# A change to a kernel

A Trainium2 kernel in Tile. Each change is traced through the code before it is run; then its result is given, and at the end why.

## The inputs

From the reference program:

~~~python
D_MODEL = 1024
BATCH = 1
SEQ = 256
DEPTH = 2
DN_HEADS = 4
DN_DK = 128
DN_DV = 128
DN_CONV = 4
DN_CHUNK = 64
DN_WIDTH = DN_HEADS * DN_DV
POOL_WINDOWS = (2, 4, 8, 16)
POOL_GROUP = 128
POOL_WIDTH = POOL_GROUP * len(POOL_WINDOWS)
SA_HEADS = 4
SA_HEAD_DIM = 128
SA_WIDTH = SA_HEADS * SA_HEAD_DIM
IDX_HEADS = 4
IDX_DIM = 64
TOPK_MAX = 256
Q_BLOCK = 128
ROPE_THETA = 10000.0
NORM_EPS = 1e-6
N_BRANCH = 3
BRANCH_WIDTH = 512
SPLIT_SIZES = (DN_WIDTH, DN_WIDTH, DN_WIDTH, DN_WIDTH, DN_HEADS, DN_HEADS,
               POOL_WIDTH, POOL_WIDTH,
               SA_WIDTH, SA_WIDTH, SA_WIDTH, SA_WIDTH, IDX_HEADS * IDX_DIM, IDX_DIM, IDX_HEADS,
               N_BRANCH * D_MODEL)
IN_WIDTH = sum(SPLIT_SIZES)
HEAD_DIM = 64
H_SB = 4
H_FOX = 4
H_MLA = 4
H_DIL = 4
N_HEADS_OUT = H_SB + H_FOX + H_MLA + H_DIL
D_MIX = N_HEADS_OUT * HEAD_DIM
MLA_Q_LORA = 256
MLA_KV_LORA = 128
MLA_NOPE = 64
MLA_ROPE = 32
MLA_V = HEAD_DIM
N_BR = len(DIL_BRANCHES)
N_GROUPS = 4
def setup_inputs(seed=0):
    out = dict(first_inputs(seed))
    for name, value in second_inputs(seed + 1).items():
        if name != "x":
            out[name + "_2"] = value
    return out
def setup_inputs(seed=0):
    import zlib
    import numpy as np
    out = dict(_drawn_inputs(seed))
    spreads = {}
    factors = {'gate_b': 7.077,
     'dn_onorm': 4.514,
     'q_norm': 8.0,
     'k_norm': 8.0,
     'b_forget_2': 8.0,
     'g_cq_2': 8.0,
     'g_ckv_2': 8.0,
     'g_head_2': 5.798,
     'b_group_2': 8.0,
     'b_expert_2': 6.697}
    for name, (base, spread) in spreads.items():
        noise = np.random.default_rng([zlib.crc32(name.encode()), seed]).standard_normal(out[name].shape)
        drawn = base * np.exp(spread * noise) if base else spread * noise
        out[name] = jnp.asarray(drawn.astype(out[name].dtype))
    for name, factor in factors.items():
        out[name] = (out[name] * factor).astype(out[name].dtype)
    return out
~~~

## The kernel

This version passes the check below. Parts that the changes do not touch are left out, as marked.

~~~python
import math
from contextlib import ExitStack, contextmanager
import numpy as np
import concourse.bass as bass
import concourse.tile as tile
from concourse import mybir
F32 = mybir.dt.float32
F32R = mybir.dt.float32r
BF16 = mybir.dt.bfloat16
I32 = mybir.dt.int32
AF = mybir.ActivationFunctionType
OP = mybir.AluOpType
AX = mybir.AxisListType
PSUM = bass.MemoryType.PSUM
T = 256
D = 1024
DEPTH = 2
NEG = -1.0e30
MARK = -3.0e38
SLOTS = 64
NE = 16
ALPHA = (2.0 * DEPTH) ** 0.25
THETA = 10000.0
TOPK = 64
MAGIC = 1597463007.0
RING = 5
OUT_ORDER = (0, 1, 4, 5, 2, 3, 6, 7)
ONE = dict(w4=14, w4s=2, w2=4, w2n=16, w2s=1, w1=14, w1s=3, hi=3, lo=3, pd=4, p=2, pn=2)
TWO = dict(w4=11, w4b=5, w2=4, w2a=5, w2b=5, w1=2, w1a=6, w1b=4, w1o=16, hi=3, lo=3, pd=2, p=1, pa=2, pb=3)
MOE = dict(w4=11, w2=6, w1=6, w=19, p=8)
def _rope(half):
    j = np.arange(half, dtype=np.float32)
    inv = (np.float32(THETA) ** (-(j / np.float32(half)))).astype(np.float32)
    ang = np.arange(T, dtype=np.float32)[:, None] * inv[None, :]
    c, s = np.cos(ang), np.sin(ang)
    lay = lambda a: a.reshape(2, 128, 2 * half).transpose(1, 0, 2).reshape(128, 4 * half)
    return lay(np.concatenate([c, c], 1)), lay(np.concatenate([-s, s], 1))
def _consts():
# ... lines 39 to 59 left out
    for s in (1, 2, 4, 8, 16, 32, 64):
        b["mt%d" % s] = ((i[:, None] // (2 * s) == i[None, :] // (2 * s)) & (i[:, None] // s % 2 == 0)
                         & (i[None, :] // s % 2 == 1)) * 1.0
    b["identb"] = np.eye(128)
    b["causal"] = np.where(i[None, :] <= i[:, None], 0.0, NEG)
    b["causal01"] = (i[None, :] <= i[:, None]) * 1.0
    b["sb_t"] = np.where(i[:, None] < i[None, :], 0.0, NEG)
# ... lines 67 to 76 left out
        cnt = np.minimum(t + 1, w).astype(np.float32)
# ... lines 78 to 81 left out
    for src, off, lst, dt in ((f, fo, fl, np.float32), (b, bo, bl, ml_dtypes.bfloat16)):
# ... lines 83 to 91 left out
_FO, _FC, _BO, _BC, _BANDA, _BANDB = _consts()
_PV = {}
_W1 = {}
_W2 = {}
def _lay_t(w):
    k, n = w.shape
    return list(w.reshape(k // 128, 128, n // 128, 128).transpose(2, 1, 0, 3).reshape(n // 128, 128, k))
def _lay_n(w, kk):
    k, n = w.shape
    c = w.reshape(k // 128, 128, n).transpose(1, 0, 2)
    return [c[:, i:i + kk].reshape(128, -1) for i in range(0, k // 128, kk)]
def _pieces(groups, index):
    out = []
    for name, ps in groups:
        index[name] = (len(out), [p.shape[1] for p in ps])
        for p in ps:
            if p.shape[1] < 1024:
                p = np.concatenate([p, np.zeros((128, 1024 - p.shape[1]), p.dtype)], 1)
            out.append(p)
    return np.stack(out)
def _first_pieces(start, n):
    widths = {i0 + j: w for i0, ws in _W1.values() for j, w in enumerate(ws)}
    return [(i, widths[i]) for i in range(start, start + n)]
def arrays(inputs):
    cols = []
    def add(name, a):
        a = np.asarray(a).reshape(-1, 128)
        _PV[name] = (sum(c.shape[0] for c in cols), a.shape[0])
        cols.append(a)
# ... lines 121 to 125 left out
    pv = np.ascontiguousarray(np.concatenate(cols, 0).T)
# ... lines 127 to 130 left out
    rv = np.ascontiguousarray(np.concatenate(rows))[None, :]
    wr = np.concatenate([inputs["w_group_2"], inputs["w_expert_2"]], axis=2)
    wr = np.ascontiguousarray(wr.reshape(DEPTH, 8, 128, 20).transpose(0, 2, 1, 3))
# ... lines 134 to 166 left out
class K:
    def __init__(self, tc, ctx, I, out, stop=None):
        self.tc, self.nc, self.I, self.out, self.stop = tc, tc.nc, I, out, stop
        nc = tc.nc
        pool = lambda name, bufs, **k: ctx.enter_context(tc.tile_pool(name=name, bufs=bufs, **k))
        self.cp = pool("const", 1)
        self.xp = pool("xp", 1)
        self.sm = pool("small", 2)
        self.ring = pool("ring", RING)
        ld = nc.sync.dma_start
        const = lambda name, n, dt=F32: self.cp.tile([128, n], dt, name=name)
        self.x = self.xp.tile([128, 2, D], F32, name="x")
        xin = I["x"][0].rearrange("(b p) d -> p b d", p=128)
        nf, nb, npv, nr = _FC.shape[1], _BC.shape[1], I["pv"].shape[1], I["rv"].shape[1]
        fc, bc, pv, rv = const("fc", nf), const("bc", nb, BF16), const("pv", npv), const("rv", nr)
        self.wr = self.cp.tile([128, DEPTH, 8, 20], F32, name="wr")
        self.early, self.loads, self.bufs = [], 0, ONE
        early = lambda n: self.early.extend(
            self.load(I["p1"][0, i, :, :w], w) for i, w in _first_pieces(len(self.early), n))
        for tb in range(2):
# ... lines 187 to 192 left out
        ld(rv, bass.AP(tensor=I["rv"].tensor, offset=I["rv"].offset, ap=[[0, 128], [1, nr]]))
# ... lines 194 to 198 left out
        self.pv = {k: pv[:, o:o + n] for k, (o, n) in _PV.items()}
        self.rv = []
# ... lines 201 to 206 left out
    def phase(self, name, bufs):
        with self.tc.tile_pool(name=name, bufs=1, reuse_waits="tile") as self.wp, \
                self.tc.tile_pool(name=name + "p", bufs=1, space=PSUM, reuse_waits="tile") as self.pp:
            self.bufs, self.sub, self.loads = bufs, "", 0
            yield
    def _t(self, tag, n, name, shape, dt):
        tag = tag + self.sub if tag + self.sub in self.bufs else tag
        t = self.wp.tile([128, n], dt, name=name, tag=tag, bufs=self.bufs[tag])
        if len(shape) < 2:
            return t
        t = t[:, :math.prod(shape)]
        letters = "abcd"[:len(shape)]
        return t.rearrange("p (%s) -> p %s" % (" ".join(letters), " ".join(letters)),
                           **dict(zip(letters[:-1], shape[:-1])))
    def w4(self, name, *shape, dt=F32):
        return self._t("w4", 1024, name, shape, dt)
    def w2(self, name, *shape, dt=F32):
        return self._t("w2", 512, name, shape, dt)
    def w1(self, name, *shape, dt=F32):
        return self._t("w1", 256, name, shape, dt)
    def big(self, name, n, dt=F32):
        ts = [self.w4(name, 4, T, dt=dt) for _ in range((n + 3) // 4)]
        return [ts[i // 4][:, i % 4] for i in range(n)]
    def s(self, name, *shape, bufs=2, dt=F32):
        return self.sm.tile([128] + list(shape), dt, name=name, bufs=bufs)
    def junk(self, n):
        return self.sm.tile([128, 256], BF16, name="junk", tag="junk" + self.sub, bufs=2)[:, :n]
    def bank(self, tag=None):
        if tag is None:
            tag = "p" + self.sub if "p" + self.sub in self.bufs else "p"
        return self.pp.tile([128, 512], F32, name=tag, tag=tag, bufs=self.bufs[tag])
    def dbank(self):
        return self.bank("pd")
    def bank4(self):
        return self.bank().rearrange("p (h n) -> p h n", h=4)
    def mm(self, out, lhsT, rhs, start, stop):
        self.nc.tensor.matmul(out, lhsT, rhs, start=start, stop=stop, skip_group_check=True)
    def mm3(self, out, lhsT, rhs, start, stop):
        self.mm(out, lhsT[0], rhs[0], start, False)
        self.mm(out, lhsT[0], rhs[1], False, False)
        self.mm(out, lhsT[1], rhs[0], False, stop)
    def tr(self, out, in_):
        n = in_.shape[0]
        self.nc.tensor.transpose(out, in_, self.c["ident"][:n, :n])
    def load(self, src, n=1024):
        more = self.bufs.get("w", 0)
        if self.loads % (RING + more) < RING:
            t = self.ring.tile([128, 1024], F32, name="w", tag="w")
        else:
            t = self.wp.tile([128, 1024], F32, name="w", tag="w", bufs=more)
        self.loads += 1
        self.nc.sync.dma_start(t[:, :n], src)
        return t[:, :n]
    def split(self, a, hi, lo):
        self.nc.scalar.copy(hi, a)
        self.nc.vector.tensor_tensor(lo, a, hi.bitcast(F32), op=OP.subtract)
    def piece(self, src, n):
        w = self.early.pop(0) if self.early else self.load(src, n)
        hi = self.wp.tile([128, 1024], F32R, name="hi", tag="hi", bufs=self.bufs["hi"])[:, :n]
        lo = self.wp.tile([128, 1024], F32R, name="lo", tag="lo", bufs=self.bufs["hi"])[:, :n]
        self.split(w, hi, lo)
        return hi, lo
    def group(self, blk, l, name):
        i0, ns = (_W1 if blk == 1 else _W2)[name]
        for j, n in enumerate(ns):
            yield self.piece(self.I["p%d" % blk][l, i0 + j, :, :n], n)
    def proj_t(self, blk, l, name, act, use, per=1):
        kk = len(act[0])
        i, ps = 0, None
        for hi, lo in self.group(blk, l, name):
            v = [a.rearrange("p (k n) -> p k n", k=kk) for a in (hi, lo)]
            for j in range(per):
# ... lines 279 to 287 left out
                i += 1
    def proj_n(self, blk, l, name, act, n, use, extra=None):
        kk = len(act[0])
        k, g, ps = 0, 0, None
# ... lines 292 to 309 left out
    def rsqrt(self, dst, a):
        V = self.nc.vector
        sh = list(a.shape)
        t = self.sm.tile(sh, F32, name="rsq_t", tag="rsq_t" + self.sub)
        h = self.sm.tile(sh, F32, name="rsq_h", tag="rsq_h" + self.sub)
        V.tensor_scalar(dst.bitcast(I32), a.bitcast(I32), -0.5, MAGIC, op0=OP.mult, op1=OP.add)
        V.tensor_scalar(h, a, -0.5, None, op0=OP.mult)
        for _ in range(3):
            V.tensor_tensor(t, dst, dst, op=OP.mult)
            V.tensor_tensor(t, t, h, op=OP.mult)
            V.scalar_tensor_tensor(dst, t, 1.5, dst, op0=OP.add, op1=OP.mult)
    def rstd(self, dst, a, scale, eps):
        self.nc.vector.tensor_scalar(a, a, scale, eps, op0=OP.mult, op1=OP.add)
        self.rsqrt(dst, a)
    def softplus(self, dst, src, shape):
        nc = self.nc
        t = self.s("sp", *shape)
        nc.scalar.activation(t, src, AF.Abs)
        nc.scalar.activation(t, t, AF.Exp, scale=-1.0)
        nc.scalar.activation(t, t, AF.Ln, bias=1.0)
        nc.vector.scalar_tensor_tensor(dst, src, 0.0, t, op0=OP.max, op1=OP.add)
    def affine(self, i, dst, ps, scale, bias):
        nc = self.nc
        if i % 2:
# ... lines 334 to 345 left out
    def transposed(self, src, name, scale=None, bias=None, keep=True, table=None):
        full = self.big(name, 8) if keep else None
        hi, lo = self.big(name + "h", 8, F32R), self.big(name + "l", 8, F32R)
        for c in range(8):
            ps = self.bank()[:, :T]
            for tb in range(2):
                self.tr(ps[:, tb * 128:(tb + 1) * 128], src[tb][:, c * 128:(c + 1) * 128])
            col = lambda a: None if a is None else a[:, c:c + 1]
            f = full[c] if keep else self.w1("trf")
            r = self.affine(c, f, ps, col(scale), col(bias))
            if c == 0 and table:
                p = self.nc.scalar.preload_act_table_set(table)
                self.tc.add_manual_dep(p.ins, r.ins.name, mybir.DependencyInfo(
                    mybir.DependencyClass.NoSync, mybir.DependencyReason.DATA), reason="table")
            self.split(f, hi[c], lo[c])
        return full, (hi, lo)
    def rope(self, dst, src, cos, sin, half):
        V = self.nc.vector
        n = src.shape[1]
        bc = lambda a: a[:, None, :].to_broadcast([128, n, a.shape[1]])
        t = self.w2("ropet")[:, :n * 2 * half].rearrange("p (n d) -> p n d", n=n)
        V.tensor_tensor(t[:, :, :half], src[:, :, half:], bc(sin[:, :half]), op=OP.mult)
        V.tensor_tensor(t[:, :, half:], src[:, :, :half], bc(sin[:, half:]), op=OP.mult)
        V.tensor_tensor(dst, src, bc(cos), op=OP.mult)
        return t
    def softmax(self, ps, scale, dst):
        V = self.nc.vector
# ... lines 373 to 393 left out
    def layer1(self, l):
        nc, I, c, b = self.nc, self.I, self.c, self.b
        V, A = nc.vector, nc.scalar
        x = self.x
        pv = {k[:-1]: v for k, v in self.pv.items() if k.endswith(str(l)) and not k[:-1].endswith("_2")}
        rv = self.rv[l]
        bank, bank4, w1, w2, w4, s = self.bank, self.bank4, self.w1, self.w2, self.w4, self.s
        tok = lambda i: slice(i * 128, (i + 1) * 128)
# ... lines 402 to 414 left out
        for tb in range(2):
            A.activation(h[tb], x[:, tb], AF.Square, accum_out=ss[:, tb:tb + 1])
        self.rstd(r, ss, 1.0 / D, 1e-6)
        for tb in range(2):
            V.tensor_scalar(h[tb], x[:, tb], r[:, tb:tb + 1], None, op0=OP.mult)
        _, hT = self.transposed(h, "hT", pv["norm_g"], keep=False)
# ... lines 421 to 441 left out
        def conv(g, i, ps):
            y = z[g][:, i]
            tap = lambda j: cw[:, j * 12 + g * 4 + i:j * 12 + g * 4 + i + 1]
            A.activation(y, ps, AF.Copy, scale=tap(3))
            for j in (2, 1, 0):
                d = 3 - j
                V.scalar_tensor_tensor(y[:, d:], ps[:, :T - d], tap(j), y[:, d:], op0=OP.mult, op1=OP.add)
        def silu2(dst, src, t):
            A.activation(t, src, AF.Tanh, scale=0.5)
            V.scalar_tensor_tensor(dst, t, 1.0, src, op0=OP.add, op1=OP.mult)
# ... lines 452 to 456 left out
        zT = lambda g, h, ch: z[g][:, h, tok(ch)]
        beta, ga, gg, ea, ng = s("beta", 2, 4), s("ga", 2, 4), s("gg", 2, 4), s("ea", 4), s("ng", 2, 4)
        A.activation(beta, ba[:, :, 0:4], AF.Tanh, scale=0.5)
        V.tensor_scalar(beta, beta, 0.5, 0.5, op0=OP.mult, op1=OP.add)
# ... lines 461 to 464 left out
        V.tensor_tensor(ng, gg, bc4(ea), op=OP.mult)
        V.tensor_scalar(gg, ng, -1.0, None, op0=OP.mult)
        self.sub = "n"
        ps = bank()
# ... lines 469 to 477 left out
        self.sub = "n"
        kt = [t4("kt0"), t4("kt1")]
        sq, sk, rq, rk = s("sq", 2, 4), s("sk", 2, 4), s("rq", 2, 4), s("rk", 2, 4)
        for g, dst in ((1, sk), (0, sq)):
# ... lines 482 to 494 left out
        V.tensor_tensor(br, beta, rk, op=OP.mult)
        V.tensor_tensor(tl, tl, rk[:, 0], op=OP.mult)
        V.scalar_tensor_tensor(nkb, eg[:, 1], -1.0, br[:, 1], op0=OP.mult, op1=OP.mult)
        V.tensor_scalar(sv, beta, 0.5, None, op0=OP.mult)
        V.tensor_scalar(rq, rq, 128.0 ** -0.5, None, op0=OP.mult)
        m4 = lambda m: (c if m in c else b)[m][:, None, :].to_broadcast([128, 4, 128])
        LT, AT, TT, TN = [], [], [], []
        for ch in range(2):
# ... lines 503 to 515 left out
            L = t4("L")
# ... lines 517 to 528 left out
            V.tensor_tensor(tn, tn, m4("ident"), op=OP.add)
            V.scalar_tensor_tensor(tt, lt, -1.0, m4("mt1"), op0=OP.mult, op1=OP.mult)
            V.tensor_tensor(tt, tt, m4("ident"), op=OP.add)
# ... lines 532 to 535 left out
        for st in (2, 4, 8, 16, 32, 64):
# ... lines 537 to 563 left out
        ps = bank4()
# ... lines 565 to 567 left out
        ps = bank4()
# ... lines 569 to 571 left out
        ps = bank4()
# ... lines 573 to 575 left out
        ps = bank4()
# ... lines 577 to 580 left out
        ps = bank4()
# ... lines 582 to 585 left out
        on = [t4("on0"), t4("on1")]
# ... lines 587 to 597 left out
        V.tensor_tensor(rq2, rq, rq, op=OP.mult)
        V.tensor_tensor(so, so, rq2, op=OP.mult)
        self.rstd(ro, so, 1.0 / 128, 1e-6)
        V.tensor_tensor(ro, ro, rq, op=OP.mult)
        V.tensor_scalar(ro, ro, 0.5, None, op0=OP.mult)
        for ch in range(2):
            V.tensor_tensor(on[ch], on[ch], ro[:, ch, :, None].to_broadcast([128, 4, 128]), op=OP.mult)
        self.sub = ""
# ... lines 606 to 630 left out
        for qb in range(2):
            S = 128 * (qb + 1)
# ... lines 633 to 675 left out
        def gates(n):
            gt[n] = self.big("gt", 8)
            pt("g%d" % n, lambda j, ps: A.activation(gt[n][j], ps, AF.Tanh, scale=0.5,
                                                     bias=hgb[:, n * 8 + j:n * 8 + j + 1]))
        def branch(n, br, last):
            act = ([br[0][:, j] for j in range(4)], [br[1][:, j] for j in range(4)])
            def use(i, ps):
                if n == 1:
                    V.scalar_tensor_tensor(mg[i], gt[n][i], 1.0, ps, op0=OP.add, op1=OP.mult)
                    return
                t = w1("mt")
                V.scalar_tensor_tensor(t, gt[n][i], 1.0, ps, op0=OP.add, op1=OP.mult)
                V.tensor_tensor(mg[i], mg[i], t, op=OP.add)
                if last:
                    self.split(mg[i], mgs[0][i], mgs[1][i])
            self.proj_t(1, l, "b%d" % n, act, use, per=2)
# ... lines 692 to 697 left out
        for qb in range(2):
# ... lines 699 to 703 left out
            mk = self.sm.tile([128, T], BF16, name=f"mk{qb}")
# ... lines 705 to 708 left out
        self.sub = "s"
        oc = (w4("och", 4, T, dt=F32R), w4("ocl", 4, T, dt=F32R))
        for h in range(4):
            pT = w2("pT")
            pst = bank()
            for qb in range(2):
                S = 128 * (qb + 1)
# ... lines 716 to 730 left out
        self.sub = ""
# ... lines 732 to 744 left out
        branch(0, oa, True)
        def use(hf, tb, ps):
            cs = slice(hf * 512, (hf + 1) * 512)
            V.scalar_tensor_tensor(x[:, tb, cs], ps, 0.5, x[:, tb, cs], op0=OP.mult, op1=OP.add)
        self.proj_n(1, l, "out", mgs, 512, use)
    def layer2(self, l, xT, xs):
        nc, I, c, b = self.nc, self.I, self.c, self.b
        V, A = nc.vector, nc.scalar
        pv = {k[:-3]: v for k, v in self.pv.items() if k.endswith("_2" + str(l))}
        rv = self.rv[l]
        bank, bank4, w1, w2, w4, s = self.bank, self.bank4, self.w1, self.w2, self.w4, self.s
        half = lambda h: slice((h % 2) * 64, (h % 2) * 64 + 64)
        tok = lambda i: slice(i * 128, (i + 1) * 128)
# ... lines 758 to 777 left out
        def heads(scale, logits, nbr=1):
            pts = []
            for j in range(2):
                pt_ = (w4("pt2")[:, :768], w2("pt1")[:, :384]) if nbr == 3 else (w2("pt")[:, :384],)
                at = lambda br: pt_[br // 2][:, (br % 2) * 384:(br % 2) * 384 + 384]
                for qb in range(2):
                    S = 128 * (qb + 1)
# ... lines 785 to 803 left out
        def weigh(g, pts, values):
            parts = []
            for j in range(2):
                lst = []
                for br, p in enumerate(pts[j]):
                    lst.append((values(j, 0, br), p[:, 0:256], 0))
                    lst.append((values(j, 1, br), p[:, 256:384], 128))
                parts.append(lst)
            pv_pair(g, parts)
        def attend(g, scale, logits, values):
            weigh(g, heads(scale, logits), values)
        sbqk = w4("sbqk", 4, T)
        pt("sbqk", lambda i, ps: A.activation(sbqk[:, i], ps, AF.Copy, scale=0.125) if i < 2
           else V.tensor_copy(sbqk[:, i], ps))
        self.sub = "a"
# ... lines 819 to 832 left out
                    V.tensor_tensor(a[:, o:o + 128], a[:, o:o + 128], c["striu"], op=OP.mult)
# ... lines 834 to 840 left out
        self.sub = ""
        vv = w4("vv", 2, 512)
        pn("vv", 512, lambda g, tb, ps: A.copy(vv[:, tb], ps))
        self.sub = "a"
# ... lines 845 to 847 left out
        self.sub = ""
# ... lines 849 to 869 left out
        self.sub = "b"
        wuq = self.load(I["w_uq_2"][l].rearrange("(k p) n -> p k n", p=128), 768).rearrange("p (k n) -> p k n", k=2)
        wkv = self.load(I["w_ukv_2"][l], 512)
        mq, mk, mv = w4("mq", 4, T), w4("mk", 4, T), w2("mv", 2, 256)
        for tb in range(2):
# ... lines 875 to 896 left out
        for hp in range(2):
            def logits(j, qb, ps, br):
                h = 2 * hp + j
                self.mm(ps, mq[0:96, h, tok(qb)], mk[0:96, h, :128 * (qb + 1)], True, False)
                self.mm(ps[:, tok(qb)], b["identb"], b["causal"], False, True)
            attend(4 + hp, 96.0 ** -0.5, logits, lambda j, i, br: mv[:, i, (2 * hp + j) * 64:(2 * hp + j) * 64 + 64])
        self.sub = ""
# ... lines 904 to 925 left out
        self.sub = "b"
        for hp in range(2):
            def logits(j, qb, ps, br):
                m = br * 2 + hp
                self.mm(ps, rot(m)[half(j), tok(qb)], rot(6 + m)[half(j), :128 * (qb + 1)], br in (0, 2), False)
                dm = b["dil%d" % br]
                self.mm(ps, b["identb"], dm[:, 128:384] if qb else dm[:, 0:128], False, br > 0)
            pts.append(heads(0.125, logits, 3))
        self.sub = ""
# ... lines 935 to 937 left out
        self.sub = "a"
# ... lines 939 to 942 left out
        for hp in range(2):
            uf = []
            for j in range(2):
# ... lines 946 to 949 left out
                uf.append(u)
            def logits(j, qb, ps, br):
                h = 2 * hp + j
                self.mm(ps, fqk[half(h), hp, tok(qb)], fqk[half(h), 2 + hp, :128 * (qb + 1)], True, False)
                if qb:
                    self.mm(ps[:, 0:128], lf[:, 0, h:h + 1].to_broadcast([128, 128]), c["stril"], False, False)
                    self.mm(ps[:, 0:128], uf[j][:, tok(1)], c["ones"], False, False)
                self.mm(ps[:, tok(qb)], uf[j][:, tok(qb)], c["stril"], False, False)
                self.mm(ps[:, tok(qb)], b["identb"], b["causal"], False, True)
            attend(2 + hp, 1.0, logits, lambda j, i, br: vv[:, i, 256 + (2 * hp + j) * 64:256 + (2 * hp + j) * 64 + 64])
        self.sub = ""
        for i in (3, 4):
            pn("d%d" % i, 512 if i < 4 else 256, use_d(i))
        self.sub = "b"
        for hp in range(2):
            def values(j, i, br):
                o = br * 256 + (2 * hp + j) * 64
                return dv[i][:, o:o + 64]
            weigh(6 + hp, pts[hp], values)
        self.sub = ""
        po = [[self.bank(t) for _ in range(2)] for t in ("pd", "pb")]
        for hf in range(2):
            for tb in range(2):
                for k in range(4):
                    self.mm(po[hf][tb][:, tok(k)], xT[hf * 4 + k][:, tok(tb)], c["alpha_i"], k == 0, False)
        pieces = self.group(2, l, "out")
        for i in range(0, 8, 2):
            for hf in range(2):
                hi, lo = next(pieces)
                v = [a.rearrange("p (k n) -> p k n", k=2) for a in (hi, lo)]
                for j in range(2):
                    f = act[OUT_ORDER[i + j]]
                    for tb in range(2):
                        self.mm3(po[hf][tb], (f[0][:, tok(tb)], f[1][:, tok(tb)]), (v[0][:, j], v[1][:, j]),
                                 False, i + j == 7)
        for hf in range(2):
            for tb in range(2):
                (A.copy if tb else V.tensor_copy)(self.x[:, tb, hf * 512:(hf + 1) * 512], po[hf][tb])
        self.norm([self.x[:, 0], self.x[:, 1]])
    def norm(self, z):
        V = self.nc.vector
        st, mv, r, nm = self.s("bst", 2, 2, 6), self.s("bmv", 2, 2), self.s("brs", 2), self.s("bnm", 1)
        for tb in range(2):
            for i in range(2):
                V.bn_stats(st[:, tb, i], z[tb][:, i * 512:(i + 1) * 512])
            V.bn_aggr(mv[:, tb], st[:, tb])
        self.rstd(r, mv[:, :, 1], 1.0, 1e-5)
        V.scalar_tensor_tensor(nm, mv[:, 1, 0:1], -1.0, r[:, 1:2], op0=OP.mult, op1=OP.mult)
        self.nc.scalar.activation(z[1], z[1], AF.Identity, scale=r[:, 1:2], bias=nm)
        V.tensor_scalar(z[0], z[0], mv[:, 0, 0:1], r[:, 0:1], op0=OP.subtract, op1=OP.mult)
    def first_of(self, eq, rev, n, name):
        V = self.nc.vector
        V.tensor_tensor(eq, eq, rev[:, None, :].to_broadcast([128, 2, n]), op=OP.mult)
        m = self.s(name, 2, bufs=1)
        V.tensor_reduce(m, eq, axis=AX.X, op=OP.max)
        V.tensor_tensor(eq, eq, m[:, :, None].to_broadcast([128, 2, n]), op=OP.is_equal)
    def moe(self, l, zh, x1):
        tc, nc, I, c, b = self.tc, self.nc, self.I, self.c, self.b
        V, A_ = nc.vector, nc.scalar
        pv = {k[:-3]: v for k, v in self.pv.items() if k.endswith("_2" + str(l))}
        rv = self.rv[l]
        bank, w1, w2, w4 = self.bank, self.w1, self.w2, self.w4
        tok = lambda i: slice(i * 128, (i + 1) * 128)
        sm = lambda name, *sh: self.s("e" + name, *sh, bufs=1)
        zs = []
        for tb in range(2):
            p = (w4("zsh", dt=F32R), w4("zsl", dt=F32R))
            self.split(zh[tb], *p)
            zs.append(p)
        lg = sm("lg", 2, 20)
        ps = bank()
        for tb in range(2):
            for k in range(8):
                self.mm(ps[:, tb * 20:tb * 20 + 20], x1[k][:, tok(tb)], self.wr[:, l, k], k == 0, k == 7)
        V.tensor_tensor(lg, ps[:, 0:40].rearrange("p (b n) -> p b n", b=2),
                        rv["b_route"][:, None, :].to_broadcast([128, 2, 20]), op=OP.add)
        g, e = lg[:, :, 0:4], lg[:, :, 4:20]
        bc = lambda a, n: a[:, :, None].to_broadcast([128, 2, n])
        gm, gs, gw = sm("gm", 2), sm("gs", 2), sm("gw", 2)
        V.tensor_reduce(gm, g, axis=AX.X, op=OP.max)
        gx, goh = sm("gx", 2, 4), sm("goh", 2, 4)
        V.tensor_tensor(goh, g, bc(gm, 4), op=OP.is_equal)
        V.tensor_tensor(gx, g, bc(gm, 4), op=OP.subtract)
        A_.activation(gx, gx, AF.Exp)
        V.tensor_reduce(gs, gx, axis=AX.X, op=OP.add)
# ... lines 1035 to 1044 left out
        V.tensor_reduce(t1, em, axis=AX.X, op=OP.max)
        V.tensor_tensor(o1, em, bc(t1, 16), op=OP.is_equal)
        self.first_of(o1, c["rev16"], 16, "f1")
        V.scalar_tensor_tensor(em, o1, MARK, em, op0=OP.mult, op1=OP.add)
        V.tensor_reduce(t2, em, axis=AX.X, op=OP.max)
        V.tensor_tensor(o2, em, bc(t2, 16), op=OP.is_equal)
        self.first_of(o2, c["rev16"], 16, "f2")
        A = sm("A", 2, 16)
        V.tensor_tensor(A, o1, o2, op=OP.add)
        ps = bank()
        self.mm(ps[:, 0:16], c["striu"], A[:, 0], True, False)
        self.mm(ps[:, 16:32], c["striu"], A[:, 1], False, False)
        self.mm(ps[:, 16:32], c["ones"], A[:, 0], False, False)
        self.mm(ps[:, 32:48], c["ones"], A[:, 0], False, False)
        self.mm(ps[:, 32:48], c["ones"], A[:, 1], False, True)
        pos, pa, cnt = sm("pos", 2, 16), sm("pa", 2, 16), sm("cnt", 16)
        V.tensor_copy(pos, ps[:, 0:32].rearrange("p (b n) -> p b n", b=2))
        V.tensor_copy(cnt, ps[:, 32:48])
        V.scalar_tensor_tensor(pa, pos, 1.0, A, op0=OP.add, op1=OP.mult)
        V.tensor_scalar(pa, pa, -1.0, None, op0=OP.add)
        Ds = []
        for tb in range(2):
            d_ = w4("D", NE, SLOTS, dt=F32R)
            V.tensor_tensor(d_, c["slot"][:, None, :].to_broadcast([128, NE, SLOTS]),
                            pa[:, tb, :, None].to_broadcast([128, NE, SLOTS]), op=OP.is_equal)
            Ds.append(d_)
        g1, g2 = sm("g1", 2), sm("g2", 2)
        V.tensor_tensor(g2, t2, t1, op=OP.subtract)
        A_.activation(g2, g2, AF.Exp)
        V.tensor_scalar(g1, g2, 1.0, None, op0=OP.add)
        V.reciprocal(g1, g1)
        V.tensor_tensor(g1, g1, gw, op=OP.mult)
        V.tensor_tensor(g2, g2, g1, op=OP.mult)
        G, G2 = sm("G", 2, 16), sm("G2", 2, 16)
        V.tensor_tensor(o1, o1, bc(g1, 16), op=OP.mult)
        V.tensor_tensor(o2, o2, bc(g2, 16), op=OP.mult)
        V.tensor_tensor(G, o1, o2, op=OP.add)
        V.scalar_tensor_tensor(G2, pos, float(SLOTS), G, op0=OP.is_ge, op1=OP.mult)
        ov = zh
        for t in ov:
            nc.gpsimd.memset(t, 0.0)
        self.overflow(l, cnt, G2, x1, ov)
        acc = [[bank() for _ in range(2)] for _ in range(2)]
        for tb in range(2):
            for hf in range(2):
                for k in range(4):
                    self.mm(acc[tb][hf][:, tok(k)], x1[hf * 4 + k][:, tok(tb)], c["alpha_i"], k == 0, False)
        for e0 in range(0, NE, 4):
            xg = self.big("xg", 8)
            for k in range(8):
                ps = bank()[:, 0:256]
                for tb in range(2):
                    d_ = Ds[tb][:, e0:e0 + 4]
                    self.mm(ps, zs[tb][0][:, tok(k)], d_, tb == 0, False)
                    self.mm(ps, zs[tb][1][:, tok(k)], d_, False, tb == 1)
                self.affine(k, xg[k], ps, pv["ln1_g"][:, k:k + 1], pv["ln1_b"][:, k:k + 1])
            for e in range(e0, e0 + 4, 2):
                hTs = []
                for e_ in (e, e + 1):
# ... lines 1104 to 1115 left out
                    for f in range(4):
                        self.tr(ps[:, f], a[:, tok(f)])
                    t = w1("t", 4, 64)
                    A_.activation(t, ps[:, :, 0:64], AF.Tanh, scale=0.5)
                    V.scalar_tensor_tensor(t, t, 1.0, ps[:, :, 0:64], op0=OP.add, op1=OP.mult)
                    hT = w1("hTe", 4, 64)
                    V.tensor_tensor(hT, t, ps[:, :, 64:128], op=OP.mult)
                    hTs.append(hT)
                gt = bank()
                pair = lambda tb: Ds[tb][:, e:e + 2].rearrange("p a n -> p (a n)").bitcast(F32)
                for tb in range(2):
                    self.tr(gt[:, tok(tb)], pair(tb))
                for tb in range(2):
                    self.mm(gt[:, 256:258], pair(tb), G[:, tb, e:e + 2], tb == 0, tb == 1)
                gT = w1("gT", dt=F32R)
                V.tensor_copy(gT, gt[:, 0:256])
                gs_ = self.s("gslot", 1)
# ... lines 1133 to 1135 left out
                for hf in range(2):
                    cs = slice(hf * 512, (hf + 1) * 512)
                    ps = self.bank()
                    for f in range(4):
                        for j in range(2):
                            self.mm(ps[j * 64:j * 64 + 64], hTs[j][:, f], wc[j][f][:, 0, cs], f == 0, f == 3)
                    yh, yl = w2("yh", dt=F32R), w2("yl", dt=F32R)
                    A_.activation(yh, ps, AF.Copy, scale=gs_)
                    V.scalar_tensor_tensor(yl, ps, gs_, yh.bitcast(F32), op0=OP.mult, op1=OP.subtract)
                    for tb in range(2):
                        self.mm(acc[tb][hf], gT[:, tok(tb)], yh, False, False)
                        self.mm(acc[tb][hf], gT[:, tok(tb)], yl, False, e == NE - 2)
        for tb in range(2):
            for hf in range(2):
                cs = slice(hf * 512, (hf + 1) * 512)
                V.tensor_tensor(ov[tb][:, cs], acc[tb][hf], ov[tb][:, cs], op=OP.add)
    def load_w(self, src, k):
        t = self.load(src.rearrange("(k p) n -> p k n", p=128) if k > 1 else src)
        return t.rearrange("p (k n) -> p k n", k=k)
    def overflow(self, l, cnt, G2, x1, ov):
        tc, nc, I = self.tc, self.nc, self.I
        V = nc.vector
        mx = self.sm.tile([128, 1], F32, name="mxc", bufs=1)
        mi = self.sm.tile([128, 1], I32, name="mxi", bufs=1)
        V.tensor_reduce(mx, cnt, axis=AX.X, op=OP.max)
        V.tensor_copy(mi, mx)
        n = nc.values_load(mi[0:1, 0:1], skip_runtime_bounds_check_because="compared only")
        scr = [self.w4("oscr", 8, 128) for _ in range(2)]
        w = self.w4("ow")
        g = self.sm.tile([128, 2, 1], F32, name="ovg", bufs=1)
        ht, y = self.w2("oht", 2, T), self.w2("oy")
        acc = [[self.bank() for _ in range(2)] for _ in range(2)]
        ps = self.bank().rearrange("p (a n) -> p a n", a=2)
        with tc.If(n > SLOTS):
            with tc.For_i(0, NE, 1) as e:
                V.tensor_copy(g, G2[:, :, bass.ds(e, 1)])
                for f in range(4):
                    for i, n_ in enumerate(("w1_2", "w3_2")):
                        src = I[n_][l][bass.ds(e, 1), :, f * 128:(f + 1) * 128]
                        nc.sync.dma_start(scr[i], src.rearrange("a (k p) n -> p (a k) n", p=128))
                        for k in range(8):
                            self.mm(ps[:, i], scr[i][:, k], x1[k], k == 0, k == 7)
                    h, t = ht[:, 0], ht[:, 1]
                    nc.scalar.activation(t, ps[:, 0], AF.Tanh, scale=0.5)
                    V.scalar_tensor_tensor(t, t, 1.0, ps[:, 0], op0=OP.add, op1=OP.mult)
                    V.tensor_tensor(h, t, ps[:, 1], op=OP.mult)
                    nc.sync.dma_start(w, I["w2_2"][l][bass.ds(e, 1), f * 128:(f + 1) * 128, :].rearrange(
                        "a p n -> p (a n)"))
                    for tb in range(2):
                        for hf in range(2):
                            self.mm(acc[tb][hf], h[:, tb * 128:(tb + 1) * 128],
                                    w[:, hf * 512:(hf + 1) * 512], f == 0, f == 3)
                for tb in range(2):
                    for hf in range(2):
                        cs = slice(hf * 512, (hf + 1) * 512)
                        V.tensor_scalar(y, acc[tb][hf], g[:, tb], 0.5, op0=OP.mult, op1=OP.mult)
                        V.tensor_tensor(ov[tb][:, cs], ov[tb][:, cs], y, op=OP.add)
    def run(self):
        nc, tc = self.nc, self.tc
        out = self.out.rearrange("(b p) d -> p b d", p=128)
        fin = lambda y: [nc.sync.dma_start(out[:, i], y[i]) for i in range(2)]
        x = self.x
        with self.phase("one", ONE):
            for l in range(DEPTH):
                self.layer1(l)
                if self.stop == ("a", l):
                    return fin([x[:, 0], x[:, 1]])
        tok = [x[:, 0], x[:, 1]]
        aff = (None, None)
        for l in range(DEPTH):
            pv = {k[:-3]: v for k, v in self.pv.items() if k.endswith("_2" + str(l))}
            with self.phase(f"two{l}", TWO):
                xT, xs = self.transposed(tok, "xT", *aff, table="natural_log_exp_and_others")
                self.layer2(l, xT, xs)
            with self.phase(f"moe{l}", MOE):
                x1 = self.chan(tok, "x1", pv["ln1_g"], pv["ln1_b"])
                if self.stop == ("m", l):
                    return self.untranspose(x1, fin)
                self.moe(l, tok, x1)
                aff = (pv["ln2_g"], pv["ln2_b"])
                self.norm(tok)
                if self.stop == ("b", l) or l + 1 == DEPTH:
                    return self.untranspose(self.chan(tok, "xT", *aff), fin)
    def chan(self, src, name, scale, bias):
        full = self.big(name, 8)
        for c in range(8):
            ps = self.bank()[:, :T]
            for tb in range(2):
                self.tr(ps[:, tb * 128:(tb + 1) * 128], src[tb][:, c * 128:(c + 1) * 128])
            self.affine(c, full[c], ps, scale[:, c:c + 1], bias[:, c:c + 1])
        return full
    def untranspose(self, xT, fin):
        y = [self.w4("y0"), self.w4("y1")]
        for tb in range(2):
            for hf in range(2):
                ps = self.bank()
                for k in range(4):
                    self.tr(ps[:, k * 128:(k + 1) * 128], xT[hf * 4 + k][:, tb * 128:(tb + 1) * 128])
                (self.nc.scalar.copy if hf else self.nc.vector.tensor_copy)(y[tb][:, hf * 512:(hf + 1) * 512], ps)
        fin(y)
def kernel(**inputs):
# ... lines 1237 to 1241 left out
    for name, a in host.items():
        aps[name] = nc.dram_tensor("in_" + name, a.shape, mybir.dt.from_np(a.dtype), kind="ExternalInput").ap()
    out = nc.dram_tensor("out_0", (1, T, D), F32, kind="ExternalOutput").ap()
# ... lines 1245 to 1249 left out
~~~

## The check

Each version is built for the chip and then run in the instruction-level simulator with its race detector on. The run must end, and the outputs must be finite and agree with the reference within bounds. A version can fail by a data race, a semaphore race, a deadlock, NaN or inf, wrong values, a read of memory that it has not written, or a refusal by the build. The simulator fills memory that was never written with NaN and refuses most reads of bytes that still belong to an earlier tile. Tile gives a tile its slot at its first write; tiles of one tag take their slots in the order in which the code first writes them, while other ready work may be reordered; a deadlock over slots is found when the kernel is built.

## Change 1, to the kernel above

~~~diff
--- before.py
+++ after.py
@@ -27,7 +27,7 @@
 OUT_ORDER = (0, 1, 4, 5, 2, 3, 6, 7)
 ONE = dict(w4=14, w4s=2, w2=4, w2n=16, w2s=1, w1=14, w1s=3, hi=3, lo=3, pd=4, p=2, pn=2)
 TWO = dict(w4=11, w4b=5, w2=4, w2a=5, w2b=5, w1=2, w1a=6, w1b=4, w1o=16, hi=3, lo=3, pd=2, p=1, pa=2, pb=3)
-MOE = dict(w4=11, w2=6, w1=6, w=19, p=8)
+MOE = dict(w4=13, w2=6, w1=6, w=17, p=4, pacc=4)
 def _rope(half):
     j = np.arange(half, dtype=np.float32)
     inv = (np.float32(THETA) ** (-(j / np.float32(half)))).astype(np.float32)
@@ -60,6 +60,8 @@
     for s in (1, 2, 4, 8, 16, 32, 64):
         b["mt%d" % s] = ((i[:, None] // (2 * s) == i[None, :] // (2 * s)) & (i[:, None] // s % 2 == 0)
                          & (i[None, :] // s % 2 == 1)) * 1.0
+    b["striub"] = (i[:, None] < i[None, :]) * 1.0
+    b["onesb"] = np.ones((128, 128))
     b["identb"] = np.eye(128)
     b["causal"] = np.where(i[None, :] <= i[:, None], 0.0, NEG)
     b["causal01"] = (i[None, :] <= i[:, None]) * 1.0
@@ -967,6 +969,17 @@
                 return dv[i][:, o:o + 64]
             weigh(6 + hp, pts[hp], values)
         self.sub = ""
+        wr = self.wr[:, l]
+        gw, cs, cb = s("gw", 8, 20, bufs=1), s("rcs", 20, bufs=1), s("rcb", 20, bufs=1)
+        V.tensor_tensor(gw, wr, pv["ln1_g"][:, :, None].to_broadcast([128, 8, 20]), op=OP.mult)
+        ps = bank()
+        for k in range(8):
+            self.mm(ps[:, 0:20], c["ones"], gw[:, k], k == 0, False)
+        for k in range(8):
+            self.mm(ps[:, 20:40], pv["ln1_b"][:, k:k + 1].to_broadcast([128, 128]), wr[:, k], False, k == 7)
+        V.tensor_copy(cs, ps[:, 0:20])
+        V.tensor_tensor(cb, ps[:, 20:40], rv["b_route"], op=OP.add)
+        self.router = gw, cs, cb
         po = [[self.bank(t) for _ in range(2)] for t in ("pd", "pb")]
         for hf in range(2):
             for tb in range(2):
@@ -984,45 +997,58 @@
                                  False, i + j == 7)
         for hf in range(2):
             for tb in range(2):
-                (A.copy if tb else V.tensor_copy)(self.x[:, tb, hf * 512:(hf + 1) * 512], po[hf][tb])
-        self.norm([self.x[:, 0], self.x[:, 1]])
-    def norm(self, z):
+                A.copy(self.x[:, tb, hf * 512:(hf + 1) * 512], po[hf][tb])
+    def norm(self, src, dst, extra=None):
         V = self.nc.vector
-        st, mv, r, nm = self.s("bst", 2, 2, 6), self.s("bmv", 2, 2), self.s("brs", 2), self.s("bnm", 1)
+        st, mv, r, nm = self.s("bst", 2, 2, 6), self.s("bmv", 2, 2), self.s("brs", 2), self.s("bnm", 2)
         for tb in range(2):
             for i in range(2):
-                V.bn_stats(st[:, tb, i], z[tb][:, i * 512:(i + 1) * 512])
+                V.bn_stats(st[:, tb, i], src[tb][i])
             V.bn_aggr(mv[:, tb], st[:, tb])
         self.rstd(r, mv[:, :, 1], 1.0, 1e-5)
-        V.scalar_tensor_tensor(nm, mv[:, 1, 0:1], -1.0, r[:, 1:2], op0=OP.mult, op1=OP.mult)
-        self.nc.scalar.activation(z[1], z[1], AF.Identity, scale=r[:, 1:2], bias=nm)
-        V.tensor_scalar(z[0], z[0], mv[:, 0, 0:1], r[:, 0:1], op0=OP.subtract, op1=OP.mult)
+        V.scalar_tensor_tensor(nm, mv[:, :, 0], -1.0, r, op0=OP.mult, op1=OP.mult)
+        if extra:
+            extra(mv[:, :, 0], r)
+        for i in range(2):
+            cs = slice(i * 512, (i + 1) * 512)
+            V.tensor_scalar(dst[0][:, cs], src[0][i], r[:, 0:1], nm[:, 0:1], op0=OP.mult, op1=OP.add)
+            self.nc.scalar.activation(dst[1][:, cs], src[1][i], AF.Identity, scale=r[:, 1:2], bias=nm[:, 1:2])
     def first_of(self, eq, rev, n, name):
         V = self.nc.vector
         V.tensor_tensor(eq, eq, rev[:, None, :].to_broadcast([128, 2, n]), op=OP.mult)
         m = self.s(name, 2, bufs=1)
         V.tensor_reduce(m, eq, axis=AX.X, op=OP.max)
         V.tensor_tensor(eq, eq, m[:, :, None].to_broadcast([128, 2, n]), op=OP.is_equal)
-    def moe(self, l, zh, x1):
+    def moe(self, l, x):
         tc, nc, I, c, b = self.tc, self.nc, self.I, self.c, self.b
         V, A_ = nc.vector, nc.scalar
         pv = {k[:-3]: v for k, v in self.pv.items() if k.endswith("_2" + str(l))}
-        rv = self.rv[l]
         bank, w1, w2, w4 = self.bank, self.w1, self.w2, self.w4
         tok = lambda i: slice(i * 128, (i + 1) * 128)
         sm = lambda name, *sh: self.s("e" + name, *sh, bufs=1)
-        zs = []
-        for tb in range(2):
-            p = (w4("zsh", dt=F32R), w4("zsl", dt=F32R))
-            self.split(zh[tb], *p)
-            zs.append(p)
+        half = lambda t: [[a[:, 0:512], a[:, 512:1024]] for a in t]
+        gw, cs, cb = self.router
         lg = sm("lg", 2, 20)
-        ps = bank()
+        zT = [w4("zT", 4, T) for _ in range(2)]
+        for k in range(0, 8, 2):
+            ps = bank().rearrange("p (a n) -> p a n", a=2)
+            for i in range(2):
+                for tb in range(2):
+                    self.tr(ps[:, i, tok(tb)], x[tb][:, tok(k + i)])
+            (V.tensor_copy if k % 4 else A_.copy)(zT[k // 4][:, k % 4:k % 4 + 2], ps)
+        pl = bank()
         for tb in range(2):
             for k in range(8):
-                self.mm(ps[:, tb * 20:tb * 20 + 20], x1[k][:, tok(tb)], self.wr[:, l, k], k == 0, k == 7)
-        V.tensor_tensor(lg, ps[:, 0:40].rearrange("p (b n) -> p b n", b=2),
-                        rv["b_route"][:, None, :].to_broadcast([128, 2, 20]), op=OP.add)
+                self.mm(pl[:, tb * 20:tb * 20 + 20], zT[k // 4][:, k % 4, tok(tb)], gw[:, k], k == 0, k == 7)
+        def logits(mu, r):
+            nmu = sm("nmu", 2)
+            V.tensor_scalar(nmu, mu, -1.0, None, op0=OP.mult)
+            for tb in range(2):
+                V.scalar_tensor_tensor(lg[:, tb], cs, nmu[:, tb:tb + 1], pl[:, tb * 20:tb * 20 + 20],
+                                       op0=OP.mult, op1=OP.add)
+                V.scalar_tensor_tensor(lg[:, tb], lg[:, tb], r[:, tb:tb + 1], cb, op0=OP.mult, op1=OP.add)
+        zh = [w4("zh"), w4("zh")]
+        self.norm(half(x), zh, logits)
         g, e = lg[:, :, 0:4], lg[:, :, 4:20]
         bc = lambda a, n: a[:, :, None].to_broadcast([128, 2, n])
         gm, gs, gw = sm("gm", 2), sm("gs", 2), sm("gw", 2)
@@ -1049,25 +1075,29 @@
         V.tensor_reduce(t2, em, axis=AX.X, op=OP.max)
         V.tensor_tensor(o2, em, bc(t2, 16), op=OP.is_equal)
         self.first_of(o2, c["rev16"], 16, "f2")
-        A = sm("A", 2, 16)
+        A = self.sm.tile([128, 2, 16], BF16, name="eA", bufs=1)
         V.tensor_tensor(A, o1, o2, op=OP.add)
         ps = bank()
-        self.mm(ps[:, 0:16], c["striu"], A[:, 0], True, False)
-        self.mm(ps[:, 16:32], c["striu"], A[:, 1], False, False)
-        self.mm(ps[:, 16:32], c["ones"], A[:, 0], False, False)
-        self.mm(ps[:, 32:48], c["ones"], A[:, 0], False, False)
-        self.mm(ps[:, 32:48], c["ones"], A[:, 1], False, True)
+        self.mm(ps[:, 0:16], b["striub"], A[:, 0], True, False)
+        self.mm(ps[:, 16:32], b["striub"], A[:, 1], False, False)
+        self.mm(ps[:, 16:32], b["onesb"], A[:, 0], False, False)
+        self.mm(ps[:, 32:48], b["onesb"], A[:, 0], False, False)
+        self.mm(ps[:, 32:48], b["onesb"], A[:, 1], False, True)
         pos, pa, cnt = sm("pos", 2, 16), sm("pa", 2, 16), sm("cnt", 16)
         V.tensor_copy(pos, ps[:, 0:32].rearrange("p (b n) -> p b n", b=2))
         V.tensor_copy(cnt, ps[:, 32:48])
         V.scalar_tensor_tensor(pa, pos, 1.0, A, op0=OP.add, op1=OP.mult)
         V.tensor_scalar(pa, pa, -1.0, None, op0=OP.add)
-        Ds = []
+        Ds = [w4("D", NE, SLOTS, dt=F32R) for _ in range(2)]
+        for e0 in range(0, NE, 4):
+            for tb in range(2):
+                V.tensor_tensor(Ds[tb][:, e0:e0 + 4], c["slot"][:, None, :].to_broadcast([128, 4, SLOTS]),
+                                pa[:, tb, e0:e0 + 4, None].to_broadcast([128, 4, SLOTS]), op=OP.is_equal)
+        zs = []
         for tb in range(2):
-            d_ = w4("D", NE, SLOTS, dt=F32R)
-            V.tensor_tensor(d_, c["slot"][:, None, :].to_broadcast([128, NE, SLOTS]),
-                            pa[:, tb, :, None].to_broadcast([128, NE, SLOTS]), op=OP.is_equal)
-            Ds.append(d_)
+            p = (w4("zsh", dt=F32R), w4("zsl", dt=F32R))
+            self.split(zh[tb], *p)
+            zs.append(p)
         g1, g2 = sm("g1", 2), sm("g2", 2)
         V.tensor_tensor(g2, t2, t1, op=OP.subtract)
         A_.activation(g2, g2, AF.Exp)
@@ -1080,15 +1110,17 @@
         V.tensor_tensor(o2, o2, bc(g2, 16), op=OP.mult)
         V.tensor_tensor(G, o1, o2, op=OP.add)
         V.scalar_tensor_tensor(G2, pos, float(SLOTS), G, op0=OP.is_ge, op1=OP.mult)
-        ov = zh
-        for t in ov:
-            nc.gpsimd.memset(t, 0.0)
-        self.overflow(l, cnt, G2, x1, ov)
-        acc = [[bank() for _ in range(2)] for _ in range(2)]
-        for tb in range(2):
-            for hf in range(2):
-                for k in range(4):
-                    self.mm(acc[tb][hf][:, tok(k)], x1[hf * 4 + k][:, tok(tb)], c["alpha_i"], k == 0, False)
+        acc = [[bank("pacc") for _ in range(2)] for _ in range(2)]
+        def residual():
+            x1 = self.chan(zh, "x1", pv["ln1_g"], pv["ln1_b"])
+            for t in x:
+                nc.gpsimd.memset(t, 0.0)
+            self.overflow(l, cnt, G2, x1, x)
+            for tb in range(2):
+                for hf in range(2):
+                    for k in range(4):
+                        self.mm(acc[tb][hf][:, tok(k)], x1[hf * 4 + k][:, tok(tb)], c["alpha_i"], k == 0, False)
+                    self.mm(acc[tb][hf], c["ident"], x[tb][:, hf * 512:(hf + 1) * 512], False, False)
         for e0 in range(0, NE, 4):
             xg = self.big("xg", 8)
             for k in range(8):
@@ -1121,6 +1153,8 @@
                     hT = w1("hTe", 4, 64)
                     V.tensor_tensor(hT, t, ps[:, :, 64:128], op=OP.mult)
                     hTs.append(hT)
+                if e == 0:
+                    residual()
                 gt = bank()
                 pair = lambda tb: Ds[tb][:, e:e + 2].rearrange("p a n -> p (a n)").bitcast(F32)
                 for tb in range(2):
@@ -1145,10 +1179,7 @@
                     for tb in range(2):
                         self.mm(acc[tb][hf], gT[:, tok(tb)], yh, False, False)
                         self.mm(acc[tb][hf], gT[:, tok(tb)], yl, False, e == NE - 2)
-        for tb in range(2):
-            for hf in range(2):
-                cs = slice(hf * 512, (hf + 1) * 512)
-                V.tensor_tensor(ov[tb][:, cs], acc[tb][hf], ov[tb][:, cs], op=OP.add)
+        self.norm(acc, x)
     def load_w(self, src, k):
         t = self.load(src.rearrange("(k p) n -> p k n", p=128) if k > 1 else src)
         return t.rearrange("p (k n) -> p k n", k=k)
@@ -1208,12 +1239,12 @@
                 xT, xs = self.transposed(tok, "xT", *aff, table="natural_log_exp_and_others")
                 self.layer2(l, xT, xs)
             with self.phase(f"moe{l}", MOE):
-                x1 = self.chan(tok, "x1", pv["ln1_g"], pv["ln1_b"])
                 if self.stop == ("m", l):
-                    return self.untranspose(x1, fin)
-                self.moe(l, tok, x1)
+                    z = [self.w4("zh"), self.w4("zh")]
+                    self.norm([[a[:, 0:512], a[:, 512:1024]] for a in tok], z)
+                    return self.untranspose(self.chan(z, "x1", pv["ln1_g"], pv["ln1_b"]), fin)
+                self.moe(l, tok)
                 aff = (pv["ln2_g"], pv["ln2_b"])
-                self.norm(tok)
                 if self.stop == ("b", l) or l + 1 == DEPTH:
                     return self.untranspose(self.chan(tok, "xT", *aff), fin)
     def chan(self, src, name, scale, bias):
~~~

### Trace

1. The diff, in order.
- `MOE`: w4 11→13, w 19→17, p 8→4, new tag pacc=4.
- `_consts`: new bf16 `striub`, `onesb`.
- `layer2`: small tiles `gw`, `rcs`, `rcb`, one "p" bank, `self.router`; `x` receives the raw sum through `A.copy`, and the norm call goes.
- `norm`: new signature `(src, dst, extra)`, `nm` grows to 2 columns.
- `moe`: takes `x`; transposed `zT`, logits from `pl`, `zh` from the norm.
- `A` becomes BF16, its matmuls use the bf16 constants, `Ds` is built in four parts, and the split moves.
- `acc` moves to tag pacc; `residual()` runs `chan`, the memsets, `overflow` and the identity matmuls at `e == 0`.
- The end is `self.norm(acc, x)`. In `run`, the chan and norm calls are rearranged.

2. PSUM space. p=4 plus pacc=4 is 8 banks of 2 KiB, the whole of PSUM. `bank("pacc")` looks up `self.bufs["pacc"]`, which exists. In SBUF, w4+w is 13+17 = 30, as 11+19 was. The constants add 2×128×2 = 512 bytes and the small tiles about 800 bytes. The full total cannot be formed from the printed lines, but the growth is small.

3. Router in `layer2`. Does the group in `ps` hold? The first matmul has start for k=0 over columns 0:20, which clears the bank's bits. Columns 20:40 begin without start, find clear bits and overwrite. Both copies out follow. `c["ones"]`, `gw`, `wr` and the `ln1_b` broadcast are all F32. Summing g·w over channels on all rows gives `cs`, and b·w plus `b_route` gives `cb`. The logits are r·(z·gw − mu·cs) + cb, which is the norm's affine form expanded. This closes.

4. `self.router` lives in `self.sm`, outside the phases, with bufs=1. Layer 1 rewrites it after layer 0's moe has read it. The local `gw` in moe is rebound to `sm("gw", 2)`, whose name is "egw", only after the `pl` matmuls were issued. The tags differ, so there is no clash.

5. `pl` bank. The tb=1 group starts at columns 20:40 with `k == 0` and clears the bits of the bank, but the tb=0 group has already finished and its data stays. The old code used the same shape for `ps`, and the bit rule (bits cleared, data kept) makes it sound.

6. `norm`. `src[tb][i]` is a 512-column half or a pacc bank. VectorE and ScalarE may both read PSUM. `bn_stats` reads one PSUM tensor. `nm = -mean*r`, then `x*r + nm`: this agrees with (x−mean)·r. `logits` is called before the outputs, and `lg` is fully written before `g, e` are read.

7. BF16 `A` holds 0 or 1, and sums to 0 or 1 per entry because o1 and o2 are distinct. The products with 0/1 matrices accumulate in FP32, so the counts are exact. Both matmul operands are bf16, so the operand pair is uniform.

8. w4 slots. Order of first writes: zT 2, zh 2, D 2, zs 4, xg 2 = 12. x1 takes the free one and a released zT slot. At that point zh 2, D 2, zs 4, xg 2, x1 2 are live, 12 of 13. `overflow` wants oscr 2 and ow 1; one slot is free and zh's two come free after `chan` has read them. That is three, exactly enough, provided the left-out lines 1104–1115 use no w4 tile.

9. "p" slots in `overflow`, which the diff leaves alone while p drops to 4. Its lines are `acc = [[self.bank() for _ in range(2)] for _ in range(2)]` and `ps = self.bank().rearrange(...)`. `self.bank()` with tag None and sub "" gives tag "p". That makes five tiles on four slots. The `acc` made in `moe` is pacc and is not passed in. Can the fifth tile ever obtain a slot?

10. By hand, e=0, f=0. `self.mm(ps[:, i], ...)` writes `ps` first: slot 1. Then `self.mm(acc[tb][hf], h..., f == 0, f == 3)` writes acc[0][0], acc[0][1], acc[1][0]: slots 2, 3, 4. The write to acc[1][1] needs a fifth. The three accs are not released until the `V.tensor_scalar(y, acc[tb][hf], ...)` after f=3. `ps` is written and read again at f=1, 2 and 3.

11. Could reordering finish all use of `ps` before acc[1][1] is first written? At f=1, `V.tensor_tensor(h, t, ps[:, 1], op=OP.mult)` reads `ps` and overwrites `h` in the single tile `ht`. It must wait for the f=0 matmul into acc[1][1], which reads that `h`. So the release of `ps` waits for the f=1 multiply, the multiply waits for the acc[1][1] matmul, and that matmul waits for the slot. Nor can acc[0][0] be freed, since its last accumulation at f=3 needs h of f=3, behind the same multiply. The cycle is closed.

12. Does the `tc.If(n > SLOTS)` avoid it when no expert overflows? Slot allocation is done at scheduling over the traced body, whatever the run-time value. In the old table p=8 held these five, with moe's own `acc` first written only afterwards, so the count was never tight.

13. Remaining places. Banks taken before `residual()` (`pl`, the xg banks, the hidden-layer banks) have readers that are already issued and come free, which does not help with five tiles live together. The matmul `self.mm(acc[tb][hf], c["ident"], x[tb]...)` is F32 by F32, adds onto bits set by the residual matmuls, and follows the memset by a tracked dependency. The `x` memset waits for the norm and the transposes that read `x`. The early stop path uses w4 "zh" normally.

14. Weighing. Steps 2 to 8 and 13 show nothing wrong in values, legality or space in printed lines. Steps 9 to 12 show a cycle over slots of tag "p" in `overflow`, certain on every schedule and met while the kernel is scheduled, before any simulation. The left-out lines cannot add a slot to the tag. The expected failure is a deadlock over PSUM slots, reported at build.

Verdict before the run: it deadlocks (chance of passing: 4 in 100).

### Result

The version deadlocked.

~~~text
DeadlockException: Deadlock detected!
Tile p_9900 (needed by I-9941, InstMatmult from kernel.py::245) is waiting for a slot of tag 'p' (without tag= or offset=, a tile's tag is its name) of pool 'moe0p' (bufs=4); all of that tag's slots are held by p_9897, p_9898, p_9899, p_9901.
If the tiles on a line above must be live at the same time, raise bufs= for their tag or give some of them another tag.
  line 1276, in kernel: with tile.TileContext(nc) as tc, ExitStack() as ctx:
~~~

## Trying a fix

Steps 9 to 11 found this fault. I-9941 is the first write of acc[1][1], tile p_9900; p_9897, p_9898, p_9899 are the other accumulators and p_9901 is `ps`. Four of the five need other slots, and `pacc` stands unused until `overflow` ends.

~~~diff
--- before.py
+++ after.py
@@ -1196,5 +1196,5 @@
         g = self.sm.tile([128, 2, 1], F32, name="ovg", bufs=1)
         ht, y = self.w2("oht", 2, T), self.w2("oy")
-        acc = [[self.bank() for _ in range(2)] for _ in range(2)]
+        acc = [[self.bank("pacc") for _ in range(2)] for _ in range(2)]
         ps = self.bank().rearrange("p (a n) -> p a n", a=2)
         with tc.If(n > SLOTS):
~~~

In `overflow` only `ps` stays on tag p, and four accumulators fit pacc=4. The accumulators of `moe` are first written after that call, so they take the slots once released, and their `k == 0` matmuls start afresh. PSUM stays at eight banks. The risks are the exact count of 13 w4 tiles and router values that the deadlock hid; the message at least lies past the first uses of `oscr` and `ow`. Chance of passing: 87 in 100.

The patched version passed the check.

The pass shows that the build orders the program and its values agree; whether a run entered the overflow branch is not shown, and the patched version was not run on a chip. The patch cures the fault for the check, keeping `p=4, pacc=4`. It makes the accumulators of `moe` wait until those of `overflow` have released their `pacc` slots. "Four of the five need other slots" is too strong: five tiles exceed four slots by one, so moving one would fit the count.

## Why change 1 failed

The rule, given under "The check" and named in the message, is that tiles of one tag share its `bufs` slots and each takes one at its first write. What protected `overflow` before the change was `p=8`: its five tiles fitted, because the `acc` of `moe`, then also on that tag, was first written only after `overflow`.

On a chip. The build stops while the instructions are being ordered, so no program exists and nothing reaches a chip.

The trace in hindsight. The forecast of a deadlock was right. Steps 9 to 11 decided it and hold. Step 12 is borne out too: the build stopped without any run-time count.

Step 8 rested on the left-out lines of the hidden layer using no w4 tile. Its count recomputes to 12 live of 13, with three needed and three available: the one free slot and the two of `zh`. The message names only tag 'p', but p_9899 already holds its slot, so the matmul that first writes it and reads `ow` had been placed, and `oscr` and `ow` had their slots. The patched version leaves the w4 tiles as they were and builds, so 13 slots suffice there, though the left-out lines stay unseen.

The value arguments in steps 3 to 7 were not tested by the failing build. The patched version keeps those lines and passes as a whole, which agrees with them but tests none of them alone.

To carry over. When a change lowers `bufs` for a tag or moves some tiles to a new tag, count the tiles of the old tag that must be live together in every helper still using it, including code inside a conditional that the diff leaves alone.
